# A change to a kernel

A Trainium2 kernel in Tile. Each change is traced through the code before it is run; then its result is given, and at the end why.

## The inputs

From the reference program:

~~~python
D_MODEL = 2048
BATCH = 1
SEQ = 256
DEPTH = 1
HEAD_DIM = 128
NORM_EPS = 1e-6
SB_HEADS = 8
SB_WIDTH = SB_HEADS * HEAD_DIM
SB_BLOCK = 128
CONV_WIDTH = 1024
CONV_KERNEL = 31
SGU_WIDTH = 1024
SGU_GROUPS = 8
SGU_CHUNK = 128
DIL_PATTERNS = ((128, 1), (512, 4), (2048, 16))
DIL_NGROUPS = 3
DIL_SLOTS = 8
DIL_WIDTH = DIL_SLOTS * HEAD_DIM
DIL_BLOCK = 128
N_BRANCH = 4
BRANCH_WIDTH = 1024
IN_SIZES = (SB_WIDTH, SB_WIDTH, SB_WIDTH, SB_WIDTH,
            CONV_WIDTH, CONV_WIDTH, CONV_WIDTH,
            SGU_WIDTH, SGU_WIDTH, SGU_WIDTH,
            DIL_NGROUPS * DIL_WIDTH, DIL_NGROUPS * DIL_WIDTH,
            DIL_WIDTH, DIL_WIDTH)
IN_WIDTH = 18432
kernel_name = "hybrid_sb_conv_sgu_dilated_block"
_first_inputs = setup_inputs
_narrow_inputs = setup_inputs
~~~

The reference program's inputs, by name, type and shape:

~~~text
x: float32 [1, 256, 2048]
norm_g: float32 [1, 2048]
w_in: float32 [1, 2048, 18432]
conv_w: float32 [1, 31, 1024]
conv_b: float32 [1, 1024]
conv_ln_g: float32 [1, 1024]
conv_ln_b: float32 [1, 1024]
sgu_ln_g: float32 [1, 1024]
sgu_ln_b: float32 [1, 1024]
sgu_w: float32 [1, 8, 128, 128]
sgu_b: float32 [1, 8, 128]
w_branch: float32 [1, 4, 1024, 2048]
w_gate: float32 [1, 2048, 8192]
b_gate: float32 [1, 8192]
w_out: float32 [1, 2048, 2048]
final_g: float32 [2048]
~~~

## The kernel

This version passes the check below.

~~~python
from contextlib import ExitStack
import numpy as np
import concourse.bass as bass
import concourse.tile as tile
from concourse import mybir
from concourse._compat import with_exitstack
F32 = mybir.dt.float32
F32R = mybir.dt.float32r
AF = mybir.ActivationFunctionType
ALU = mybir.AluOpType
AX = mybir.AxisListType
P = 128
S = 256
D = 2048
KD = D // P
BW = 1024
KB = BW // P
NH = 8
TAPS = 31
EPS = 1e-6
SCALE = 128 ** -0.5
NEG = -1.0e30
SPLIT_AHEAD = 300
CONV_BEHIND = 100
OFF = dict(a_q=0, a_k=1024, a_v=2048, a_g=3072, b_a=4096, b_b=5120, b_g=6144,
           c_u=7168, c_v=8192, c_g=9216, d_q=10240, d_k=13312, d_v=16384, d_g=17408)
BRANCH = dict(a=0, b=1, c=2, d=3)
def weight_plan():
    plan = []
    def t(name, i):
        plan.append(("in", OFF[name] // P + i))
    def n(name):
        for c in range(2):
            for q in range(4):
                plan.append(("inN", OFF[name] // 512 + c, q))
    def gate(b):
        for i in range(8):
            plan.append(("gate", BRANCH[b] * 16 + 2 * i))
            plan.append(("gate", BRANCH[b] * 16 + 2 * i + 1))
            plan.append(("br", BRANCH[b], i))
    n("d_v")
    for h in range(0, NH, 2):
        t("d_g", h)
        t("d_g", h + 1)
        for hh in (h, h + 1):
            for g in range(3):
                t("d_q", 8 * g + hh)
                t("d_k", 8 * g + hh)
    for i in range(8):
        t("b_a", i)
        t("b_b", i)
    gate("d")
    n("a_v")
    for h in range(0, NH, 2):
        t("a_g", h)
        t("a_g", h + 1)
        for hh in (h, h + 1):
            t("a_q", hh)
            t("a_k", hh)
    for i in range(8):
        t("b_g", i)
    gate("b")
    n("c_v")
    for i in range(8):
        t("c_u", i)
        t("c_g", i)
    gate("a")
    gate("c")
    for c in range(4):
        for q in range(4):
            plan.append(("out", c, q))
    return plan
C_ID, C_TRI, C_ONE, C_NEGM = 0, 128, 256, 384
C_N = 768
V_NG, V_BG, V_CW, V_CB, V_LG, V_LB = 0, 16, 80, 328, 336, 344
V_N = 352
@with_exitstack
def hybrid_block(ctx: ExitStack, tc, w, x, xT, vec, cst, dmask, sgu_wT, sgu_lg, sgu_lb, sgu_b, final_g, out):
    nc = tc.nc
    V, A, T = nc.vector, nc.scalar, nc.tensor
    cp = ctx.enter_context(tc.tile_pool(name="cst", bufs=1))
    big = ctx.enter_context(tc.tile_pool(name="big", bufs=1))
    y_p = ctx.enter_context(tc.tile_pool(name="y", bufs=2))
    t8_p = ctx.enter_context(tc.tile_pool(name="t8", bufs=3))
    st_p = ctx.enter_context(tc.tile_pool(name="st", bufs=3))
    sp_p = ctx.enter_context(tc.tile_pool(name="sp", bufs=5))
    ev_p = ctx.enter_context(tc.tile_pool(name="ev", bufs=2))
    qk_p = ctx.enter_context(tc.tile_pool(name="qk", bufs=6))
    sc_p = ctx.enter_context(tc.tile_pool(name="sc", bufs=3))
    sm_p = ctx.enter_context(tc.tile_pool(name="sm", bufs=4))
    ps_mm = ctx.enter_context(tc.tile_pool(name="psm", bufs=2, space=bass.MemoryType.PSUM))
    ps_2 = ctx.enter_context(tc.tile_pool(name="ps2", bufs=1, space=bass.MemoryType.PSUM))
    ps_s = ctx.enter_context(tc.tile_pool(name="pss", bufs=2, space=bass.MemoryType.PSUM))
    plan = weight_plan()
    pos = [0]
    def load_weights(expect, pieces=1, between=None):
        i = pos[0]
        assert plan[i] == expect, (plan[i], expect)
        pos[0] += 1
        st = st_p.tile([P, 2048], F32, tag="st", name="st")
        n = 2048 // pieces
        for c in range(pieces):
            nc.sync.dma_start(st[:, c * n:(c + 1) * n], w[i][:, c * n:(c + 1) * n])
            if between is not None:
                between(c)
        return st
    def split(hi, lo, src):
        A.activation(hi, src, AF.Copy)
        V.tensor_sub(lo, src, hi.bitcast(F32))
    def next_weights(expect, his=None, los=None):
        st = load_weights(expect)
        res = []
        for c in range(2):
            hi = his[c] if his else sp_p.tile([P, 1024], F32R, tag="hi", name="hi")[:]
            lo = los[c] if los else sp_p.tile([P, 1024], F32R, tag="lo", name="lo")[:]
            with tc.high_priority(SPLIT_AHEAD):
                split(hi, lo, st[:, c * 1024:(c + 1) * 1024])
            res.append((hi, lo))
        return res
    pending = []
    def later(n, fn):
        pending.append([n, fn])
    def tick():
        due = []
        for e in list(pending):
            e[0] -= 1
            if e[0] <= 0:
                pending.remove(e)
                due.append(e[1])
        for fn in due:
            fn()
    def flush():
        while pending:
            tick()
    vec_sb = cp.tile([P, V_N], F32, name="vec_sb")
    nc.scalar.dma_start(vec_sb[:, 0:V_BG], vec[:, 0:V_BG])
    cst_sb = cp.tile([P, C_N], F32, name="cst_sb")
    warm = sm_p.tile([P, 2], F32, tag="rc", bufs=1, name="warm")
    nc.gpsimd.memset(warm[:], 1.0)
    A.activation(warm[:], warm[:], AF.Copy)
    ident = cst_sb[:, C_ID:C_ID + P]
    tri = cst_sb[:, C_TRI:C_TRI + P]
    ones = cst_sb[:, C_ONE:C_ONE + P]
    negm = cst_sb[:, C_NEGM:C_NEGM + 384]
    def rsqrt(dst, src, n, shape):
        w = shape[1]
        sc = ev_p.tile([P, 2, w], F32, tag="bt" if w == S else f"rs{w}", name="rs")
        vp, sq = sc[:, 0, :], sc[:, 1, :]
        V.tensor_scalar(vp, src, 1.0 / n, EPS, op0=ALU.mult, op1=ALU.add)
        A.activation(sq, vp, AF.Sqrt)
        V.reciprocal(dst, sq)
        if shape[1] == 1:
            V.scalar_tensor_tensor(sq, dst, vp, dst, op0=ALU.mult, op1=ALU.mult)
        else:
            V.tensor_mul(sq, dst, dst)
            V.tensor_mul(sq, sq, vp)
        V.tensor_scalar(sq, sq, -0.5, 1.5, op0=ALU.mult, op1=ALU.add)
        V.tensor_mul(dst, dst, sq)
    xt = big.tile([P, KD, S], F32, tag="m16", name="xt")
    xu = [y_p.tile([P, KD, S], F32R, tag="y", name=f"xu{i}") for i in range(2)]
    xhl = big.tile([P, KD, 2 * S], F32R, tag="xhl", name="xhl")
    rstd = sm_p.tile([P, S], F32, tag="mean", bufs=1, name="rstd")
    rstd_n = cp.tile([P, 2], F32, name="rstd_n")
    def load_x(k, n):
        nc.sync.dma_start(xt[:, k:k + n, :], xT[:, k:k + n, :])
    def norm_g(k):
        return vec_sb[:, V_NG + k:V_NG + k + 1]
    def split_x(k):
        A.activation(xu[0][:, k, :], xt[:, k, :], AF.Copy, scale=norm_g(k))
        V.scalar_tensor_tensor(xu[1][:, k, :], xt[:, k, :], norm_g(k), xu[0][:, k, :].bitcast(F32),
                               op0=ALU.mult, op1=ALU.subtract)
    def make_h():
        nc.sync.dma_start(cst_sb[:], cst)
        red = ev_p.tile([P, 2, S], F32, tag="bt", name="red")
        rd2 = ev_p.tile([P, 2, S], F32, tag="bt", name="rd2")
        for q in range(4):
            if q % 2 == 0:
                xsq = t8_p.tile([P, KB, S], F32, tag="t8", name="xsq")
            part = xsq[:, 4 * (q % 2):4 * (q % 2) + 4, :]
            A.activation(part, xt[:, 4 * q:4 * q + 4, :], AF.Square)
            V.tensor_reduce((red if q < 2 else rd2)[:, q % 2, :], part.rearrange("p k t -> p t k"),
                            axis=AX.X, op=ALU.add)
        V.tensor_add(red[:], red[:], rd2[:])
        pp = ps_2.tile([P, 2, 512], F32, tag="a2", name="pp")
        pst, psn = pp[:, 0, :], pp[:, 1, :]
        T.matmul(pst[:, :S], ones, red[:, 0, :], start=True, stop=False)
        T.matmul(pst[:, :S], ones, red[:, 1, :], start=False, stop=True)
        rsqrt(rstd[:], pst[:, :S], float(D), [P, S])
        for q in range(4):
            for k in range(4 * q, 4 * q + 4):
                V.scalar_tensor_tensor(xt[:, k, :], xt[:, k, :], norm_g(k), rstd[:], op0=ALU.mult, op1=ALU.mult)
            ks = slice(4 * q, 4 * q + 4)
            split(xhl[:, ks, 0:S], xhl[:, ks, S:2 * S], xt[:, ks, :])
        for b in range(2):
            T.matmul(psn[:, b:b + 1], rstd[0:1, b * P:(b + 1) * P], ones[0:1, 0:1], start=True, stop=True)
        V.tensor_copy(rstd_n[:], psn[:, 0:2])
    def mm_t(ps, j, weights, rhs, nk):
        for k in range(nk):
            hi, lo = weights[k // 8]
            o = (k % 8) * P
            def full(start, stop):
                T.matmul(ps[:, j, :], hi[:, o:o + P], rhs[:, k, :], start=start, stop=stop)
            def half():
                T.matmul(ps[:, j, 0:S], lo[:, o:o + P], rhs[:, k, 0:S], start=False, stop=False)
            if k < nk - 1:
                full(k == 0, False)
                half()
            else:
                half()
                full(False, True)
    def unit_t(e0, e1):
        ps = ps_mm.tile([P, 2, 512], F32, tag="mm", name="ps")
        mm_t(ps, 0, next_weights(e0), xhl, KD)
        mm_t(ps, 1, next_weights(e1), xhl, KD)
        tick()
        return ps
    def evac(ps, dst):
        bt = ev_p.tile([P, 2, S], F32, tag="bt", name="bt")
        A.activation(bt[:], ps[:, :, S:2 * S], AF.Copy)
        V.tensor_add(dst, ps[:, :, 0:S], bt[:])
    def ft(name, i):
        return ("in", OFF[name] // P + i)
    def proj_t(e0, e1):
        ps = unit_t(e0, e1)
        dst = qk_p.tile([P, 2, S], F32, tag="qk", name="dst")
        evac(ps, dst[:])
        return dst
    def mm_n(ps, weights, k0, lh, first, last, tbs=(0, 1)):
        for kk in range(4):
            hi, lo = weights[kk // 2]
            o = (kk % 2) * 512
            for tb in tbs:
                st = first and kk == 0
                sp = last and kk == 3
                T.matmul(ps[:, tb, :], lh(k0 + kk, 0, tb), hi[:, o:o + 512], start=st, stop=False)
                T.matmul(ps[:, tb, :], lh(k0 + kk, 0, tb), lo[:, o:o + 512], start=False, stop=False)
                T.matmul(ps[:, tb, :], lh(k0 + kk, 1, tb), hi[:, o:o + 512], start=False, stop=sp)
    def x_lh(k, part, tb):
        return xhl[:, k, part * S + tb * P:part * S + (tb + 1) * P]
    def xu_lh(k, part, tb):
        return xu[part][:, k, tb * P:(tb + 1) * P]
    def first_weights(q, expect):
        if q == 0:
            st = load_weights(expect, 4, lambda c: load_x(2 * c, 2) if c < 2 else None)
        elif q == 1:
            st = load_weights(expect, 2, lambda c: load_x(4 + 4 * c, 4))
        else:
            st = load_weights(expect, 1, lambda c: load_x(12, 4) if q == 2 else None)
        n = 512 if q == 0 else 1024
        res = []
        for c in range(2):
            hi = sp_p.tile([P, 1024], F32R, tag="hi", name="hi")[:]
            lo = sp_p.tile([P, 1024], F32R, tag="lo", name="lo")[:]
            for o in range(0, 1024, n):
                for k in range(n // 512):
                    split_x(4 * q + 2 * c + o // 512 + k)
                split(hi[:, o:o + n], lo[:, o:o + n], st[:, c * 1024 + o:c * 1024 + o + n])
            res.append((hi, lo))
        return res
    def proj_n(name, c, step=None, first=False):
        ps = ps_mm.tile([P, 2, 512], F32, tag="mm", name="psn")
        for q in range(4):
            e = ("inN", OFF[name] // 512 + c, q)
            wts = first_weights(q, e) if first and c == 0 else next_weights(e)
            mm_n(ps, wts, 4 * q, xu_lh if first else x_lh, q == 0, q == 3)
            if q % 2:
                tick()
            if step is not None:
                step()
        if first and c == 0:
            make_h()
        return ps
    def proj_v(name, step=None, first=False):
        v = t8_p.tile([P, 2, BW], F32, tag="t8", name="v")
        for c in range(2):
            ps = proj_n(name, c, step=step, first=first)
            for tb in range(2):
                A.activation(v[:, tb, c * 512:(c + 1) * 512], ps[:, tb, :], AF.Copy,
                             scale=rstd_n[:, tb:tb + 1] if first else 1.0)
        return v
    def new_y():
        return y_p.tile([P, KB, 2 * S], F32R, tag="y", name="y")
    def put_y(y, i, n, src):
        A.activation(y[:, i:i + n, 0:S], src, AF.Copy)
        V.tensor_sub(y[:, i:i + n, S:2 * S], src, y[:, i:i + n, 0:S].bitcast(F32))
    def gate_proj(b, y, first=False, sink=None, step=None):
        bi = BRANCH[b]
        for i in range(8):
            gt = proj_t(("gate", bi * 16 + 2 * i), ("gate", bi * 16 + 2 * i + 1))
            for j in range(2):
                c = V_BG + bi * 16 + 2 * i + j
                A.activation(gt[:, j, :], gt[:, j, :], AF.Sigmoid, bias=vec_sb[:, c:c + 1])
            ps = ps_2.tile([P, 2, 512], F32, tag="a2", name="psy")
            wts = next_weights(("br", bi, i))
            for j in range(2):
                mm_t(ps, j, [wts[j]], y, KB)
            tick()
            m = merged[:, 2 * i:2 * i + 2, :]
            yt = qk_p.tile([P, 2, S], F32, tag="qk", name="yt")
            evac(ps, yt[:])
            if first:
                V.tensor_mul(m, yt[:], gt[:])
            else:
                V.tensor_mul(yt[:], yt[:], gt[:])
                if sink is None:
                    V.tensor_add(m, m, yt[:])
                else:
                    V.tensor_add(yt[:], yt[:], m)
                    sink(i, yt)
            if step is not None:
                step()
    vd = proj_v("d_v", first=True)
    nc.gpsimd.dma_start(vec_sb[:, V_BG:], vec[:, V_BG:])
    dm = big.tile([P, KD, S], F32, tag="m16", name="dm")
    dmv = dm[:].rearrange("p a b -> p (a b)")
    nc.gpsimd.dma_start(dmv[:, 0:1152], dmask)
    yd = new_y()
    def d_head(h, sg):
        e0 = sc_p.tile([P, 3, P], F32, tag="e0", bufs=1, name="e0")
        e1 = sc_p.tile([P, 3, S], F32, tag="e1", bufs=1, name="e1")
        sm = sm_p.tile([P, 16], F32, tag="sm", name="sm")
        def scores(g, qk, qs):
            s = ps_s.tile([P, 512], F32, tag="s", name="s")
            T.matmul(s[:, 0:P], qk[:, 0, 0:P], qk[:, 1, 0:P], start=True, stop=True)
            qh, ql, kh, kl = qs[0][:, 0, P:S], qs[1][:, 0, P:S], qs[0][:, 1, :], qs[1][:, 1, :]
            T.matmul(s[:, P:P + S], qh, kh, start=True, stop=False)
            T.matmul(s[:, P:P + S], qh, kl, start=False, stop=False)
            T.matmul(s[:, P:P + S], ql, kh, start=False, stop=True)
            V.tensor_tensor_reduce(e0[:, g, :], s[:, 0:P], dmv[:, g * P:(g + 1) * P], 1.0, -3.0e38,
                                   op0=ALU.add, op1=ALU.max, accum_out=sm[:, g:g + 1])
            V.tensor_tensor_reduce(e1[:, g, :], s[:, P:P + S], dmv[:, 384 + g * S:384 + (g + 1) * S], 1.0, -3.0e38,
                                   op0=ALU.add, op1=ALU.max, accum_out=sm[:, 3 + g:4 + g])
            if g == 2:
                softmax()
        def softmax():
            V.tensor_reduce(sm[:, 6:8], sm[:, 0:6].rearrange("p (b g) -> p b g", b=2), axis=AX.X, op=ALU.max)
            V.tensor_scalar(sm[:, 8:10], sm[:, 6:8], -SCALE, None, op0=ALU.mult)
            for b, e in enumerate((e0, e1)):
                A.activation(e[:], e[:], AF.Exp, bias=sm[:, 8 + b:9 + b], scale=SCALE, accum_out=sm[:, 10 + b:11 + b])
            V.reciprocal(sm[:, 12:14], sm[:, 10:12])
            for b, e in enumerate((e0, e1)):
                V.tensor_add(e[:, 0, :], e[:, 0, :], e[:, 1, :])
                V.tensor_add(e[:, 0, :], e[:, 0, :], e[:, 2, :])
                V.tensor_scalar(e[:, 0, :], e[:, 0, :], sm[:, 12 + b:13 + b], None, op0=ALU.mult)
            later(1, transpose)
        def transpose():
            pT = sc_p.tile([P, 384], F32, tag="pT", bufs=1, name="pT")
            po = ps_2.tile([P, 2, 512], F32, tag="a2", name="po")
            pp, o = po[:, 0, :], po[:, 1, :]
            T.transpose(pp[:, 0:P], e0[:, 0, :], ident)
            T.transpose(pp[:, P:2 * P], e1[:, 0, 0:P], ident)
            T.transpose(pp[:, 2 * P:3 * P], e1[:, 0, P:S], ident)
            A.activation(pT[:], pp[:, 0:384], AF.Copy)
            later(1, lambda: values(pT, o))
        def values(pT, o):
            T.matmul(o[:, 0:S], vd[:, 0, h * P:(h + 1) * P], pT[:, 0:S], start=True, stop=False)
            T.matmul(o[:, P:S], vd[:, 1, h * P:(h + 1) * P], pT[:, S:384], start=False, stop=True)
            V.tensor_mul(sg[:, h % 2, :], o[:, 0:S], sg[:, h % 2, :])
            if h % 2:
                put_y(yd, h - 1, 2, sg[:])
        for g in range(3):
            qk = proj_t(ft("d_q", 8 * g + h), ft("d_k", 8 * g + h))
            qs = [sc_p.tile([P, 2, S], F32R, tag=t, bufs=1, name=t) for t in ("e3", "e4")]
            split(qs[0][:], qs[1][:], qk[:])
            later(1, lambda g=g, qk=qk, qs=qs: scores(g, qk, qs))
    for h0 in range(0, NH, 2):
        sg = proj_t(ft("d_g", h0), ft("d_g", h0 + 1))
        A.activation(sg[:], sg[:], AF.Silu)
        d_head(h0, sg)
        d_head(h0 + 1, sg)
    glu = t8_p.tile([P, KB, S], F32, tag="t8", name="glu")
    cv = t8_p.tile([P, KB, S], F32, tag="t8", name="cv")
    taps = [(i, lag) for i in range(8) for lag in range(TAPS)]
    def conv(n):
        for _ in range(min(n, len(taps))):
            i, lag = taps.pop(0)
            t = V_CW + i * TAPS + TAPS - 1 - lag
            wc = vec_sb[:, t:t + 1]
            dst, src = cv[:, i, lag:S], glu[:, i, 0:S - lag]
            with tc.high_priority(-CONV_BEHIND):
                if lag == 0:
                    V.tensor_scalar(dst, src, wc, vec_sb[:, V_CB + i:V_CB + i + 1], op0=ALU.mult, op1=ALU.add)
                else:
                    V.scalar_tensor_tensor(dst, src, wc, dst, op0=ALU.mult, op1=ALU.add)
    for i in range(8):
        ab = proj_t(ft("b_a", i), ft("b_b", i))
        A.activation(ab[:, 1, :], ab[:, 1, :], AF.Sigmoid)
        V.tensor_mul(glu[:, i, :], ab[:, 0, :], ab[:, 1, :])
        conv(4)
    flush()
    merged = big.tile([P, KD, S], F32, tag="m16", name="merged")
    gate_proj("d", yd, first=True, step=lambda: conv(27))
    def chan_sum(src):
        red = ev_p.tile([P, 2, S], F32, tag="bt", name="red")
        V.tensor_reduce(red[:, 0, :], src.rearrange("p c t -> p t c"), axis=AX.X, op=ALU.add)
        ps = ps_2.tile([P, 2, 512], F32, tag="a2", name="pcs")
        T.matmul(ps[:, 0, 0:S], ones, red[:, 0, :], start=True, stop=True)
        return ps[:, 0, :]
    def bc8(ap):
        return ap.unsqueeze(1).to_broadcast([P, KB, S])
    def conv_norm():
        pm = chan_sum(cv[:])
        mean = sm_p.tile([P, S], F32, tag="mean", bufs=1, name="mean")
        A.activation(mean[:], pm[:, 0:S], AF.Copy, scale=1.0 / BW)
        V.tensor_sub(cv[:], cv[:], bc8(mean[:]))
        csq = t8_p.tile([P, KB, S], F32, tag="t8", name="csq")
        A.activation(csq[:], cv[:], AF.Square)
        pv = chan_sum(csq[:])
        rsqrt(mean[:], pv[:, 0:S], float(BW), [P, S])
        V.tensor_mul(cv[:], cv[:], bc8(mean[:]))
        for i in range(8):
            A.activation(cv[:, i, :], cv[:, i, :], AF.Silu, bias=vec_sb[:, V_LB + i:V_LB + i + 1],
                         scale=vec_sb[:, V_LG + i:V_LG + i + 1])
    one_r = sc_p.tile([P, 2 * P], F32R, tag="e0", bufs=1, name="one_r")
    A.activation(one_r[:], cst_sb[:, C_TRI:C_ONE + P], AF.Copy)
    tri_r, ones_r = one_r[:, 0:P], one_r[:, P:2 * P]
    va = proj_v("a_v", step=None)
    ya = new_y()
    def a_pair(h0):
        sg = proj_t(ft("a_g", h0), ft("a_g", h0 + 1))
        A.activation(sg[:], sg[:], AF.Silu)
        conv(10)
        zm = sc_p.tile([P, 2, 384], F32, tag="e1", bufs=1, name="zm")
        sph = sc_p.tile([P, 2, 384], F32R, tag="e3", bufs=1, name="sph")
        spl = sc_p.tile([P, 2, 384], F32R, tag="e4", bufs=1, name="spl")
        sp = sc_p.tile([P, 2, 384], F32, tag="e2", bufs=1, name="sp")
        def scores(j, qk):
            z = ps_s.tile([P, 512], F32, tag="s", name="z")
            T.matmul(z[:, 0:S], qk[:, 1, 0:P], qk[:, 0, :], start=True, stop=True)
            T.matmul(z[:, S:384], qk[:, 1, P:S], qk[:, 0, P:S], start=True, stop=True)
            V.scalar_tensor_tensor(zm[:, j, :], z[:, 0:384], SCALE, negm, op0=ALU.mult, op1=ALU.add)
            if j:
                A.activation(sp[:], zm[:], AF.Abs)
                A.activation(sp[:], sp[:], AF.Exp, scale=-1.0)
                A.activation(sp[:], sp[:], AF.Ln, bias=1.0)
                V.scalar_tensor_tensor(sp[:], zm[:], 0.0, sp[:], op0=ALU.max, op1=ALU.add)
                split(sph[:], spl[:], sp[:])
                later(1, sums)
        def sums():
            cc = ps_2.tile([P, 2, 512], F32, tag="a2", name="cc")
            for j in range(2):
                c = cc[:, j, :]
                T.matmul(c[:, 0:384], tri_r, sph[:, j, :], start=True, stop=False)
                T.matmul(c[:, P:S], ones_r, sph[:, j, S:384], start=False, stop=False)
                T.matmul(c[:, P:S], ones_r, spl[:, j, S:384], start=False, stop=False)
                T.matmul(c[:, 0:384], tri_r, spl[:, j, :], start=False, stop=True)
                V.tensor_sub(zm[:, j, :], zm[:, j, :], c[:, 0:384])
            A.activation(zm[:], zm[:], AF.Exp)
            later(1, lambda: values(cc[:, 0, :]))
        def values(o):
            for j in range(2):
                h = h0 + j
                T.matmul(o[:, j * S:(j + 1) * S], va[:, 0, h * P:(h + 1) * P], zm[:, j, 0:S],
                         start=True, stop=False)
                T.matmul(o[:, j * S + P:(j + 1) * S], va[:, 1, h * P:(h + 1) * P], zm[:, j, S:384],
                         start=False, stop=True)
            V.tensor_mul(sg[:], o.rearrange("p (j t) -> p j t", j=2), sg[:])
            put_y(ya, h0, 2, sg[:])
        for j in range(2):
            qk = proj_t(ft("a_q", h0 + j), ft("a_k", h0 + j))
            later(1, lambda j=j, qk=qk: scores(j, qk))
            conv(9)
    for h0 in range(0, NH, 2):
        a_pair(h0)
        if h0 == 2:
            conv_norm()
    yb = new_y()
    for i in range(0, 8, 2):
        bg = proj_t(ft("b_g", i), ft("b_g", i + 1))
        A.activation(bg[:], bg[:], AF.Silu)
        V.tensor_mul(bg[:], bg[:], cv[:, i:i + 2, :])
        put_y(yb, i, 2, bg[:])
    flush()
    gate_proj("b", yb)
    swb = t8_p.tile([P, 2, NH, P], F32, tag="t8", name="swb")
    nc.gpsimd.dma_start(swb[:, 0], sgu_wT)
    nc.gpsimd.dma_start(swb[:, 1], sgu_b.unsqueeze(0).to_broadcast([P, NH, P]))
    lgb = t8_p.tile([P, 2, BW], F32, tag="t8", name="lgb")
    nc.gpsimd.dma_start(lgb[:, 0], sgu_lg.to_broadcast([P, BW]))
    nc.gpsimd.dma_start(lgb[:, 1], sgu_lb.to_broadcast([P, BW]))
    nc.gpsimd.affine_select(swb[:, 0], swb[:, 0], pattern=[[0, NH], [1, P]], compare_op=ALU.is_ge, fill=0.0,
                            base=0, channel_multiplier=-1)
    vc = t8_p.tile([P, 2, BW], F32, tag="t8", name="vc")
    for c in range(2):
        ps = proj_n("c_v", c)
        for tb in range(2):
            A.activation(vc[:, tb, c * 512:(c + 1) * 512], ps[:, tb, :], AF.Gelu_apprx_tanh)
    mv = sm_p.tile([P, 2, 2], F32, tag="mv", bufs=1, name="mv")
    bst = sm_p.tile([P, 2, 2, 6], F32, tag="bst", bufs=1, name="bst")
    rc = sm_p.tile([P, 2], F32, tag="rc", bufs=1, name="rc")
    for tb in range(2):
        for c in range(2):
            V.bn_stats(bst[:, tb, c, :], vc[:, tb, c * 512:(c + 1) * 512])
        V.bn_aggr(mv[:, tb, :], bst[:, tb, :, :])
    rsqrt(rc[:], mv[:, :, 1], 1.0, [P, 2])
    for tb in range(2):
        V.tensor_scalar(vc[:, tb, :], vc[:, tb, :], mv[:, tb, 0:1], rc[:, tb:tb + 1],
                        op0=ALU.subtract, op1=ALU.mult)
        V.tensor_mul(vc[:, tb, :], vc[:, tb, :], lgb[:, 0, :])
        V.tensor_add(vc[:, tb, :], vc[:, tb, :], lgb[:, 1, :])
    yc = new_y()
    def c_mix(i, ug):
        pz = ps_s.tile([P, 512], F32, tag="s", name="pz")
        for tb in range(2):
            T.matmul(pz[:, tb * P:(tb + 1) * P], vc[:, tb, i * P:(i + 1) * P], swb[:, 0, i, :], start=True, stop=True)
        zt = ev_p.tile([P, 2, P], F32, tag="bt", name="zt")
        V.tensor_add(zt[:], pz[:, 0:S].rearrange("p (b t) -> p b t", b=2),
                     swb[:, 1, i, :].unsqueeze(1).to_broadcast([P, 2, P]))
        V.tensor_mul(ug[:, 0, :], ug[:, 0, :], zt[:].rearrange("p b t -> p (b t)"))
        V.tensor_mul(ug[:, 0, :], ug[:, 0, :], ug[:, 1, :])
        put_y(yc, i, 1, ug[:, 0:1, :])
    for i in range(8):
        ug = proj_t(ft("c_u", i), ft("c_g", i))
        A.activation(ug[:, 0, :], ug[:, 0, :], AF.Gelu_apprx_tanh)
        A.activation(ug[:, 1, :], ug[:, 1, :], AF.Silu)
        later(2, lambda i=i, ug=ug: c_mix(i, ug))
    gate_proj("a", ya)
    flush()
    mh = y_p.tile([P, KD, S], F32R, tag="y", name="mh")
    ml = [t8_p.tile([P, KB, S], F32R, tag="t8", name=f"ml{i}") for i in range(2)]
    def sink(i, m):
        A.activation(mh[:, 2 * i:2 * i + 2, :], m[:], AF.Copy)
        V.tensor_sub(ml[i // 4][:, 2 * (i % 4):2 * (i % 4) + 2, :], m[:], mh[:, 2 * i:2 * i + 2, :].bitcast(F32))
    gate_proj("c", yc, sink=sink)
    fg = t8_p.tile([P, D], F32, tag="t8", name="fg")
    nc.gpsimd.dma_start(fg[:], final_g.to_broadcast([P, D]))
    r = big.tile([P, 2, D], F32, tag="m16", name="r")
    ss = sm_p.tile([P, 2, 4], F32, tag="ss", bufs=1, name="ss")
    def m_lh(k, part, tb):
        t = mh if part == 0 else ml[k // 8]
        k = k if part == 0 else k % 8
        return t[:, k, tb * P:(tb + 1) * P]
    sq1 = sm_p.tile([P, 2], F32, tag="rc", bufs=1, name="sq1")
    A.activation(sq1[:], ones[:, 0:2], AF.Sqrt)
    wh = big.tile([P, 4, 2, 1024], F32R, tag="xhl", name="wh")
    wl = y_p.tile([P, 2, 2, 1024], F32R, tag="y", name="wl")
    def finish(c, ps, tb):
        cs = slice(c * 512, (c + 1) * 512)
        xr = qk_p.tile([P, 512], F32, tag="qk", name="xr")
        nc.gpsimd.dma_start(xr[:], x[tb * P:(tb + 1) * P, cs])
        V.tensor_add(xr[:], ps[:, tb, :], xr[:])
        sq = ev_p.tile([P, 512], F32, tag="bt", name="sq")
        A.activation(sq[:], xr[:], AF.Square, accum_out=ss[:, tb, c:c + 1])
        V.tensor_mul(r[:, tb, cs], xr[:], fg[:, cs])
    def store(tb):
        sr = sm_p.tile([P, 1], F32, tag="sr", bufs=2, name="sr")
        V.tensor_reduce(sr[:], ss[:, tb, :], axis=AX.X, op=ALU.add)
        rf = sm_p.tile([P, 1], F32, tag="rf", bufs=2, name="rf")
        rsqrt(rf[:], sr[:], float(D), [P, 1])
        for c in range(4):
            cs = slice(c * 512, (c + 1) * 512)
            if c == 3:
                A.activation(r[:, tb, cs], r[:, tb, cs], AF.Copy, scale=rf[:])
            else:
                V.tensor_scalar(r[:, tb, cs], r[:, tb, cs], rf[:], None, op0=ALU.mult)
            (nc.scalar if c % 2 else nc.sync).dma_start(out[tb * P:(tb + 1) * P, cs], r[:, tb, cs])
    for c in range(3):
        ps = ps_mm.tile([P, 2, 512], F32, tag="mm", name="pso")
        for q in range(4):
            mm_n(ps, next_weights(("out", c, q)), 4 * q, m_lh, q == 0, q == 3)
        for tb in range(2):
            finish(c, ps, tb)
    wts = []
    for q in range(4):
        wts.append(next_weights(("out", 3, q), his=[wh[:, q, 0, :], wh[:, q, 1, :]],
                                los=[wl[:, q, 0, :], wl[:, q, 1, :]] if q < 2 else None))
    for tb in range(2):
        ps = ps_mm.tile([P, 2, 512], F32, tag="mm", name="pso")
        for q in range(4):
            mm_n(ps, wts[q], 4 * q, m_lh, q == 0, q == 3, tbs=(tb,))
        finish(3, ps, tb)
        store(tb)
    assert pos[0] == len(plan)
def _layouts(i):
    f = np.float32
    w_in, w_gate, w_br, w_out = (np.asarray(i[n])[0] for n in ("w_in", "w_gate", "w_branch", "w_out"))
    plan = weight_plan()
    w = np.empty((len(plan), P, 2048), f)
    for n, e in enumerate(plan):
        if e[0] in ("in", "gate"):
            m = w_in if e[0] == "in" else w_gate
            w[n] = m[:, e[1] * P:(e[1] + 1) * P].reshape(KD, P, P).transpose(1, 0, 2).reshape(P, 2048)
        elif e[0] == "br":
            m = w_br[e[1]][:, e[2] * 256:(e[2] + 1) * 256]
            w[n] = m.reshape(KB, P, 2, P).transpose(1, 2, 0, 3).reshape(P, 2048)
        else:
            m = w_in if e[0] == "inN" else w_out
            m = m[e[2] * 512:(e[2] + 1) * 512, e[1] * 512:(e[1] + 1) * 512]
            w[n] = m.reshape(4, P, 512).transpose(1, 0, 2).reshape(P, 2048)
    x = np.ascontiguousarray(np.asarray(i["x"])[0])
    xT = np.ascontiguousarray(x.T.reshape(KD, P, S).transpose(1, 0, 2))
    def col(a, n):
        return np.asarray(a).reshape(n, P).T
    vec = np.concatenate([
        col(i["norm_g"], 16), col(i["b_gate"], 64),
        np.asarray(i["conv_w"])[0].reshape(TAPS, KB, P).transpose(2, 1, 0).reshape(P, KB * TAPS),
        col(i["conv_b"], 8), col(i["conv_ln_g"], 8), col(i["conv_ln_b"], 8)], axis=1).astype(f, copy=False)
    r = np.arange(P)
    s, q = r[:, None], np.arange(S)[None, :]
    negm = np.concatenate([np.where(s < q, 0.0, NEG), np.where(s + P < q[:, P:], 0.0, NEG)], axis=1)
    cst = np.concatenate([np.eye(P), r[:, None] >= r[None, :], np.ones((P, P)), negm], axis=1).astype(f)
    dm = []
    for t0, n in ((0, P), (P, S)):
        rel = (r[:, None] + t0) - np.arange(n)[None, :]
        for window, dil in ((128, 1), (512, 4), (2048, 16)):
            dm.append(np.where((rel >= 0) & (rel <= window) & (rel % dil == 0), 0.0, NEG))
    dmask = np.concatenate(dm, axis=1).astype(f)
    return dict(
        w=w, x=x, xT=xT, vec=np.ascontiguousarray(vec), cst=np.ascontiguousarray(cst), dmask=dmask,
        sgu_wT=np.ascontiguousarray(np.asarray(i["sgu_w"])[0].transpose(2, 0, 1)),
        sgu_lg=np.asarray(i["sgu_ln_g"]).reshape(1, BW), sgu_lb=np.asarray(i["sgu_ln_b"]).reshape(1, BW),
        sgu_b=np.asarray(i["sgu_b"])[0], final_g=np.asarray(i["final_g"]).reshape(1, D))
def kernel(**inputs):
    import concourse.bacc as _bacc
    from concourse.bass_utils import run_bass_kernel_spmd as _run
    nc = _bacc.Bacc("TRN2", target_bir_lowering=False, num_devices=1)
    arrays, args = {}, []
    for name, a in _layouts(inputs).items():
        a = np.ascontiguousarray(a)
        arrays[f"in_{name}_dram"] = a
        args.append(nc.dram_tensor(f"in_{name}_dram", a.shape, mybir.dt.from_np(a.dtype), kind="ExternalInput").ap())
    args.append(nc.dram_tensor("out_0_dram", (S, D), F32, kind="ExternalOutput").ap())
    with tile.TileContext(nc, schedule_with_timeline_sim=True) as tc:
        hybrid_block(tc, *args)
    r = _run(nc, [arrays], core_ids=[0])
    return r.results[0]["out_0_dram"].reshape(1, S, D)
~~~

## The check

Each version is built for the chip and then run in the instruction-level simulator with its race detector on. The run must end, and the outputs must be finite and agree with the reference within bounds. A version can fail by a data race, a semaphore race, a deadlock, NaN or inf, wrong values, a read of memory that it has not written, or a refusal by the build. The simulator fills memory that was never written with NaN and refuses most reads of bytes that still belong to an earlier tile. Tile gives a tile its slot at its first write; tiles of one tag take their slots in the order in which the code first writes them, while other ready work may be reordered; a deadlock over slots is found when the kernel is built. The race detector takes semaphore waits and drains, with what follows from them, as order. Queue order serves between TensorE's matmuls and transposes, except in the row-tile case below; on another engine it does not order a compute instruction's write after an earlier compute instruction's read, whatever the distance. It also counts as data races, when nothing orders them, two engines on one PSUM bank and 32-partition quadrant, reads included; two matmuls from different row tiles of one tiling mode into one bank and quadrant; and two Pool instructions in which different Q7 cores both read or both write the same 16 partitions, the cores being counted from each operand's start partition. A wait on an engine's compute instruction covers its earlier compute instructions. Most reads of SBUF or PSUM bytes last written under another tensor's name are refused, padding included.

## Change 1, to the kernel above

~~~diff
--- before.py
+++ after.py
@@ -34,11 +34,15 @@
             for q in range(4):
                 plan.append(("inN", OFF[name] // 512 + c, q))
     def gate(b):
-        for i in range(8):
-            plan.append(("gate", BRANCH[b] * 16 + 2 * i))
-            plan.append(("gate", BRANCH[b] * 16 + 2 * i + 1))
-            plan.append(("br", BRANCH[b], i))
+        for c in range(4):
+            for q in range(4):
+                plan.append(("gateN", BRANCH[b] * 4 + c, q))
+            for q in range(2):
+                plan.append(("brN", BRANCH[b], c, q))
     n("d_v")
+    for i in range(8):
+        t("b_a", i)
+        t("b_b", i)
     for h in range(0, NH, 2):
         t("d_g", h)
         t("d_g", h + 1)
@@ -46,10 +50,10 @@
             for g in range(3):
                 t("d_q", 8 * g + hh)
                 t("d_k", 8 * g + hh)
+    gate("d")
     for i in range(8):
-        t("b_a", i)
-        t("b_b", i)
-    gate("d")
+        t("b_g", i)
+    gate("b")
     n("a_v")
     for h in range(0, NH, 2):
         t("a_g", h)
@@ -57,30 +61,27 @@
         for hh in (h, h + 1):
             t("a_q", hh)
             t("a_k", hh)
-    for i in range(8):
-        t("b_g", i)
-    gate("b")
+    gate("a")
     n("c_v")
     for i in range(8):
         t("c_u", i)
         t("c_g", i)
-    gate("a")
     gate("c")
     for c in range(4):
         for q in range(4):
             plan.append(("out", c, q))
     return plan
-C_ID, C_TRI, C_ONE, C_NEGM = 0, 128, 256, 384
-C_N = 768
-V_NG, V_BG, V_CW, V_CB, V_LG, V_LB = 0, 16, 80, 328, 336, 344
-V_N = 352
+C_ID, C_TRI, C_ONE, C_NEGM, C_SEL = 0, 128, 256, 384, 768
+C_N = 784
+V_NG, V_CW, V_CB, V_LG, V_LB = 0, 16, 264, 272, 280
+V_N = 288
 @with_exitstack
-def hybrid_block(ctx: ExitStack, tc, w, x, xT, vec, cst, dmask, sgu_wT, sgu_lg, sgu_lb, sgu_b, final_g, out):
+def hybrid_block(ctx: ExitStack, tc, w, x, xT, vec, bg, cst, dmask, sgu_wT, sgu_lg, sgu_lb, sgu_b, final_g, out):
     nc = tc.nc
     V, A, T = nc.vector, nc.scalar, nc.tensor
     cp = ctx.enter_context(tc.tile_pool(name="cst", bufs=1))
     big = ctx.enter_context(tc.tile_pool(name="big", bufs=1))
-    y_p = ctx.enter_context(tc.tile_pool(name="y", bufs=2))
+    y_p = ctx.enter_context(tc.tile_pool(name="y", bufs=1))
     t8_p = ctx.enter_context(tc.tile_pool(name="t8", bufs=3))
     st_p = ctx.enter_context(tc.tile_pool(name="st", bufs=3))
     sp_p = ctx.enter_context(tc.tile_pool(name="sp", bufs=5))
@@ -88,6 +89,7 @@
     qk_p = ctx.enter_context(tc.tile_pool(name="qk", bufs=6))
     sc_p = ctx.enter_context(tc.tile_pool(name="sc", bufs=3))
     sm_p = ctx.enter_context(tc.tile_pool(name="sm", bufs=4))
+    gt_p = ctx.enter_context(tc.tile_pool(name="gt", bufs=2))
     ps_mm = ctx.enter_context(tc.tile_pool(name="psm", bufs=2, space=bass.MemoryType.PSUM))
     ps_2 = ctx.enter_context(tc.tile_pool(name="ps2", bufs=1, space=bass.MemoryType.PSUM))
     ps_s = ctx.enter_context(tc.tile_pool(name="pss", bufs=2, space=bass.MemoryType.PSUM))
@@ -133,7 +135,7 @@
         while pending:
             tick()
     vec_sb = cp.tile([P, V_N], F32, name="vec_sb")
-    nc.scalar.dma_start(vec_sb[:, 0:V_BG], vec[:, 0:V_BG])
+    nc.scalar.dma_start(vec_sb[:, 0:V_CW], vec[:, 0:V_CW])
     cst_sb = cp.tile([P, C_N], F32, name="cst_sb")
     warm = sm_p.tile([P, 2], F32, tag="rc", bufs=1, name="warm")
     nc.gpsimd.memset(warm[:], 1.0)
@@ -157,7 +159,8 @@
         V.tensor_scalar(sq, sq, -0.5, 1.5, op0=ALU.mult, op1=ALU.add)
         V.tensor_mul(dst, dst, sq)
     xt = big.tile([P, KD, S], F32, tag="m16", name="xt")
-    xu = [y_p.tile([P, KD, S], F32R, tag="y", name=f"xu{i}") for i in range(2)]
+    xuh = y_p.tile([P, KD, S], F32R, tag="y", name="xuh")
+    xul = [t8_p.tile([P, KB, S], F32R, tag="t8", name=f"xul{i}") for i in range(2)]
     xhl = big.tile([P, KD, 2 * S], F32R, tag="xhl", name="xhl")
     rstd = sm_p.tile([P, S], F32, tag="mean", bufs=1, name="rstd")
     rstd_n = cp.tile([P, 2], F32, name="rstd_n")
@@ -166,8 +169,8 @@
     def norm_g(k):
         return vec_sb[:, V_NG + k:V_NG + k + 1]
     def split_x(k):
-        A.activation(xu[0][:, k, :], xt[:, k, :], AF.Copy, scale=norm_g(k))
-        V.scalar_tensor_tensor(xu[1][:, k, :], xt[:, k, :], norm_g(k), xu[0][:, k, :].bitcast(F32),
+        A.activation(xuh[:, k, :], xt[:, k, :], AF.Copy, scale=norm_g(k))
+        V.scalar_tensor_tensor(xul[k // 8][:, k % 8, :], xt[:, k, :], norm_g(k), xuh[:, k, :].bitcast(F32),
                                op0=ALU.mult, op1=ALU.subtract)
     def make_h():
         nc.sync.dma_start(cst_sb[:], cst)
@@ -238,7 +241,8 @@
     def x_lh(k, part, tb):
         return xhl[:, k, part * S + tb * P:part * S + (tb + 1) * P]
     def xu_lh(k, part, tb):
-        return xu[part][:, k, tb * P:(tb + 1) * P]
+        t = xul[k // 8][:, k % 8, :] if part else xuh[:, k, :]
+        return t[:, tb * P:(tb + 1) * P]
     def first_weights(q, expect):
         if q == 0:
             st = load_weights(expect, 4, lambda c: load_x(2 * c, 2) if c < 2 else None)
@@ -283,37 +287,66 @@
     def put_y(y, i, n, src):
         A.activation(y[:, i:i + n, 0:S], src, AF.Copy)
         V.tensor_sub(y[:, i:i + n, S:2 * S], src, y[:, i:i + n, 0:S].bitcast(F32))
+    bgr = cp.tile([P, 512], F32R, name="bgr")
+    sel = cp.tile([P, 16], F32R, name="sel")
+    def gate_bias():
+        b = gt_p.tile([P, 512], F32, tag="gt", name="bg_sb")
+        nc.gpsimd.dma_start(b[:], bg)
+        A.activation(sel[:], cst_sb[:, C_SEL:C_SEL + 16], AF.Copy)
+        A.activation(bgr[:], b[:], AF.Copy)
+        V.tensor_sub(bgr[32:64, :], b[32:64, :], bgr[32:64, :].bitcast(F32))
     def gate_proj(b, y, first=False, sink=None, step=None):
         bi = BRANCH[b]
-        for i in range(8):
-            gt = proj_t(("gate", bi * 16 + 2 * i), ("gate", bi * 16 + 2 * i + 1))
-            for j in range(2):
-                c = V_BG + bi * 16 + 2 * i + j
-                A.activation(gt[:, j, :], gt[:, j, :], AF.Sigmoid, bias=vec_sb[:, c:c + 1])
-            ps = ps_2.tile([P, 2, 512], F32, tag="a2", name="psy")
-            wts = next_weights(("br", bi, i))
-            for j in range(2):
-                mm_t(ps, j, [wts[j]], y, KB)
+        def y_lh(k, part, tb):
+            return y[:, k, part * S + tb * P:part * S + (tb + 1) * P]
+        for c in range(4):
+            g = bi * 4 + c
+            ps = ps_mm.tile([P, 2, 512], F32, tag="mm", name="psg")
+            for tb in range(2):
+                T.matmul(ps[:, tb, :], sel[:, g:g + 1].to_broadcast([P, P]), bgr[:], start=True, stop=False)
+            for q in range(4):
+                mm_n(ps, next_weights(("gateN", g, q)), 4 * q, x_lh, False, q == 3)
+                if q % 2:
+                    tick()
+            gt = gt_p.tile([P, 2, 512], F32, tag="gt", name="gt")
+            A.activation(gt[:], ps[:], AF.Sigmoid)
+            psy = ps_2.tile([P, 2, 512], F32, tag="a2", name="psy")
+            for q in range(2):
+                mm_n(psy, next_weights(("brN", bi, c, q)), 4 * q, y_lh, q == 0, q == 1)
             tick()
-            m = merged[:, 2 * i:2 * i + 2, :]
-            yt = qk_p.tile([P, 2, S], F32, tag="qk", name="yt")
-            evac(ps, yt[:])
+            m = merged[:, :, c * 512:(c + 1) * 512]
             if first:
-                V.tensor_mul(m, yt[:], gt[:])
+                V.tensor_mul(m, psy[:], gt[:])
             else:
-                V.tensor_mul(yt[:], yt[:], gt[:])
-                if sink is None:
-                    V.tensor_add(m, m, yt[:])
-                else:
-                    V.tensor_add(yt[:], yt[:], m)
-                    sink(i, yt)
+                V.tensor_mul(gt[:], psy[:], gt[:])
+                V.tensor_add(m, m, gt[:])
+            if sink is not None:
+                later(1, lambda c=c: sink(c))
             if step is not None:
                 step()
     vd = proj_v("d_v", first=True)
-    nc.gpsimd.dma_start(vec_sb[:, V_BG:], vec[:, V_BG:])
+    nc.gpsimd.dma_start(vec_sb[:, V_CW:], vec[:, V_CW:])
     dm = big.tile([P, KD, S], F32, tag="m16", name="dm")
     dmv = dm[:].rearrange("p a b -> p (a b)")
     nc.gpsimd.dma_start(dmv[:, 0:1152], dmask)
+    glu = t8_p.tile([P, KB, S], F32, tag="t8", name="glu")
+    cv = t8_p.tile([P, KB, S], F32, tag="t8", name="cv")
+    taps = [(i, lag) for i in range(8) for lag in range(TAPS)]
+    def conv(n):
+        for _ in range(min(n, len(taps))):
+            i, lag = taps.pop(0)
+            t = V_CW + i * TAPS + TAPS - 1 - lag
+            wc = vec_sb[:, t:t + 1]
+            dst, src = cv[:, i, lag:S], glu[:, i, 0:S - lag]
+            with tc.high_priority(-CONV_BEHIND):
+                if lag == 0:
+                    V.tensor_scalar(dst, src, wc, vec_sb[:, V_CB + i:V_CB + i + 1], op0=ALU.mult, op1=ALU.add)
+                else:
+                    V.scalar_tensor_tensor(dst, src, wc, dst, op0=ALU.mult, op1=ALU.add)
+    for i in range(8):
+        ab = proj_t(ft("b_a", i), ft("b_b", i))
+        A.activation(ab[:, 1, :], ab[:, 1, :], AF.Sigmoid)
+        V.tensor_mul(glu[:, i, :], ab[:, 0, :], ab[:, 1, :])
     yd = new_y()
     def d_head(h, sg):
         e0 = sc_p.tile([P, 3, P], F32, tag="e0", bufs=1, name="e0")
@@ -360,36 +393,16 @@
                 put_y(yd, h - 1, 2, sg[:])
         for g in range(3):
             qk = proj_t(ft("d_q", 8 * g + h), ft("d_k", 8 * g + h))
+            conv(9)
             qs = [sc_p.tile([P, 2, S], F32R, tag=t, bufs=1, name=t) for t in ("e3", "e4")]
             split(qs[0][:], qs[1][:], qk[:])
             later(1, lambda g=g, qk=qk, qs=qs: scores(g, qk, qs))
     for h0 in range(0, NH, 2):
         sg = proj_t(ft("d_g", h0), ft("d_g", h0 + 1))
         A.activation(sg[:], sg[:], AF.Silu)
+        conv(9)
         d_head(h0, sg)
         d_head(h0 + 1, sg)
-    glu = t8_p.tile([P, KB, S], F32, tag="t8", name="glu")
-    cv = t8_p.tile([P, KB, S], F32, tag="t8", name="cv")
-    taps = [(i, lag) for i in range(8) for lag in range(TAPS)]
-    def conv(n):
-        for _ in range(min(n, len(taps))):
-            i, lag = taps.pop(0)
-            t = V_CW + i * TAPS + TAPS - 1 - lag
-            wc = vec_sb[:, t:t + 1]
-            dst, src = cv[:, i, lag:S], glu[:, i, 0:S - lag]
-            with tc.high_priority(-CONV_BEHIND):
-                if lag == 0:
-                    V.tensor_scalar(dst, src, wc, vec_sb[:, V_CB + i:V_CB + i + 1], op0=ALU.mult, op1=ALU.add)
-                else:
-                    V.scalar_tensor_tensor(dst, src, wc, dst, op0=ALU.mult, op1=ALU.add)
-    for i in range(8):
-        ab = proj_t(ft("b_a", i), ft("b_b", i))
-        A.activation(ab[:, 1, :], ab[:, 1, :], AF.Sigmoid)
-        V.tensor_mul(glu[:, i, :], ab[:, 0, :], ab[:, 1, :])
-        conv(4)
-    flush()
-    merged = big.tile([P, KD, S], F32, tag="m16", name="merged")
-    gate_proj("d", yd, first=True, step=lambda: conv(27))
     def chan_sum(src):
         red = ev_p.tile([P, 2, S], F32, tag="bt", name="red")
         V.tensor_reduce(red[:, 0, :], src.rearrange("p c t -> p t c"), axis=AX.X, op=ALU.add)
@@ -411,6 +424,19 @@
         for i in range(8):
             A.activation(cv[:, i, :], cv[:, i, :], AF.Silu, bias=vec_sb[:, V_LB + i:V_LB + i + 1],
                          scale=vec_sb[:, V_LG + i:V_LG + i + 1])
+    conv_norm()
+    flush()
+    gate_bias()
+    merged = big.tile([P, 2, D], F32, tag="m16", name="merged")
+    gate_proj("d", yd, first=True)
+    yb = new_y()
+    for i in range(0, 8, 2):
+        bg = proj_t(ft("b_g", i), ft("b_g", i + 1))
+        A.activation(bg[:], bg[:], AF.Silu)
+        V.tensor_mul(bg[:], bg[:], cv[:, i:i + 2, :])
+        put_y(yb, i, 2, bg[:])
+    flush()
+    gate_proj("b", yb)
     one_r = sc_p.tile([P, 2 * P], F32R, tag="e0", bufs=1, name="one_r")
     A.activation(one_r[:], cst_sb[:, C_TRI:C_ONE + P], AF.Copy)
     tri_r, ones_r = one_r[:, 0:P], one_r[:, P:2 * P]
@@ -419,7 +445,6 @@
     def a_pair(h0):
         sg = proj_t(ft("a_g", h0), ft("a_g", h0 + 1))
         A.activation(sg[:], sg[:], AF.Silu)
-        conv(10)
         zm = sc_p.tile([P, 2, 384], F32, tag="e1", bufs=1, name="zm")
         sph = sc_p.tile([P, 2, 384], F32R, tag="e3", bufs=1, name="sph")
         spl = sc_p.tile([P, 2, 384], F32R, tag="e4", bufs=1, name="spl")
@@ -459,19 +484,10 @@
         for j in range(2):
             qk = proj_t(ft("a_q", h0 + j), ft("a_k", h0 + j))
             later(1, lambda j=j, qk=qk: scores(j, qk))
-            conv(9)
     for h0 in range(0, NH, 2):
         a_pair(h0)
-        if h0 == 2:
-            conv_norm()
-    yb = new_y()
-    for i in range(0, 8, 2):
-        bg = proj_t(ft("b_g", i), ft("b_g", i + 1))
-        A.activation(bg[:], bg[:], AF.Silu)
-        V.tensor_mul(bg[:], bg[:], cv[:, i:i + 2, :])
-        put_y(yb, i, 2, bg[:])
     flush()
-    gate_proj("b", yb)
+    gate_proj("a", ya)
     swb = t8_p.tile([P, 2, NH, P], F32, tag="t8", name="swb")
     nc.gpsimd.dma_start(swb[:, 0], sgu_wT)
     nc.gpsimd.dma_start(swb[:, 1], sgu_b.unsqueeze(0).to_broadcast([P, NH, P]))
@@ -514,14 +530,21 @@
         A.activation(ug[:, 0, :], ug[:, 0, :], AF.Gelu_apprx_tanh)
         A.activation(ug[:, 1, :], ug[:, 1, :], AF.Silu)
         later(2, lambda i=i, ug=ug: c_mix(i, ug))
-    gate_proj("a", ya)
     flush()
     mh = y_p.tile([P, KD, S], F32R, tag="y", name="mh")
     ml = [t8_p.tile([P, KB, S], F32R, tag="t8", name=f"ml{i}") for i in range(2)]
-    def sink(i, m):
-        A.activation(mh[:, 2 * i:2 * i + 2, :], m[:], AF.Copy)
-        V.tensor_sub(ml[i // 4][:, 2 * (i % 4):2 * (i % 4) + 2, :], m[:], mh[:, 2 * i:2 * i + 2, :].bitcast(F32))
+    def sink(c):
+        pt = ps_mm.tile([P, 4, S], F32, tag="mm", name="pt")
+        for f in range(4):
+            for tb in range(2):
+                o = c * 512 + f * P
+                T.transpose(pt[:, f, tb * P:(tb + 1) * P], merged[:, tb, o:o + P], ident)
+        ks = slice(4 * c, 4 * c + 4)
+        A.activation(mh[:, ks, :], pt[:], AF.Copy)
+        kl = 4 * (c % 2)
+        V.tensor_sub(ml[c // 2][:, kl:kl + 4, :], pt[:], mh[:, ks, :].bitcast(F32))
     gate_proj("c", yc, sink=sink)
+    flush()
     fg = t8_p.tile([P, D], F32, tag="t8", name="fg")
     nc.gpsimd.dma_start(fg[:], final_g.to_broadcast([P, D]))
     r = big.tile([P, 2, D], F32, tag="m16", name="r")
@@ -533,7 +556,6 @@
     sq1 = sm_p.tile([P, 2], F32, tag="rc", bufs=1, name="sq1")
     A.activation(sq1[:], ones[:, 0:2], AF.Sqrt)
     wh = big.tile([P, 4, 2, 1024], F32R, tag="xhl", name="wh")
-    wl = y_p.tile([P, 2, 2, 1024], F32R, tag="y", name="wl")
     def finish(c, ps, tb):
         cs = slice(c * 512, (c + 1) * 512)
         xr = qk_p.tile([P, 512], F32, tag="qk", name="xr")
@@ -563,7 +585,7 @@
     wts = []
     for q in range(4):
         wts.append(next_weights(("out", 3, q), his=[wh[:, q, 0, :], wh[:, q, 1, :]],
-                                los=[wl[:, q, 0, :], wl[:, q, 1, :]] if q < 2 else None))
+                                los=[sp_p.tile([P, 1024], F32R, tag="hi", name="wl")[:] for _ in range(2)] if q < 2 else None))
     for tb in range(2):
         ps = ps_mm.tile([P, 2, 512], F32, tag="mm", name="pso")
         for q in range(4):
@@ -577,28 +599,29 @@
     plan = weight_plan()
     w = np.empty((len(plan), P, 2048), f)
     for n, e in enumerate(plan):
-        if e[0] in ("in", "gate"):
-            m = w_in if e[0] == "in" else w_gate
+        if e[0] == "in":
+            m = w_in
             w[n] = m[:, e[1] * P:(e[1] + 1) * P].reshape(KD, P, P).transpose(1, 0, 2).reshape(P, 2048)
-        elif e[0] == "br":
-            m = w_br[e[1]][:, e[2] * 256:(e[2] + 1) * 256]
-            w[n] = m.reshape(KB, P, 2, P).transpose(1, 2, 0, 3).reshape(P, 2048)
         else:
-            m = w_in if e[0] == "inN" else w_out
-            m = m[e[2] * 512:(e[2] + 1) * 512, e[1] * 512:(e[1] + 1) * 512]
+            m = {"inN": w_in, "gateN": w_gate, "out": w_out}[e[0]] if e[0] != "brN" else w_br[e[1]]
+            c, q = e[-2:]
+            m = m[q * 512:(q + 1) * 512, c * 512:(c + 1) * 512]
             w[n] = m.reshape(4, P, 512).transpose(1, 0, 2).reshape(P, 2048)
     x = np.ascontiguousarray(np.asarray(i["x"])[0])
     xT = np.ascontiguousarray(x.T.reshape(KD, P, S).transpose(1, 0, 2))
     def col(a, n):
         return np.asarray(a).reshape(n, P).T
     vec = np.concatenate([
-        col(i["norm_g"], 16), col(i["b_gate"], 64),
+        col(i["norm_g"], 16),
         np.asarray(i["conv_w"])[0].reshape(TAPS, KB, P).transpose(2, 1, 0).reshape(P, KB * TAPS),
         col(i["conv_b"], 8), col(i["conv_ln_g"], 8), col(i["conv_ln_b"], 8)], axis=1).astype(f, copy=False)
     r = np.arange(P)
     s, q = r[:, None], np.arange(S)[None, :]
     negm = np.concatenate([np.where(s < q, 0.0, NEG), np.where(s + P < q[:, P:], 0.0, NEG)], axis=1)
-    cst = np.concatenate([np.eye(P), r[:, None] >= r[None, :], np.ones((P, P)), negm], axis=1).astype(f)
+    sel = (r[:, None] == np.arange(16)) | (r[:, None] == np.arange(16) + 32)
+    cst = np.concatenate([np.eye(P), r[:, None] >= r[None, :], np.ones((P, P)), negm, sel], axis=1).astype(f)
+    bg = np.zeros((P, 512), f)
+    bg[0:16] = bg[32:48] = np.asarray(i["b_gate"])[0].reshape(16, 512)
     dm = []
     for t0, n in ((0, P), (P, S)):
         rel = (r[:, None] + t0) - np.arange(n)[None, :]
@@ -606,7 +629,7 @@
             dm.append(np.where((rel >= 0) & (rel <= window) & (rel % dil == 0), 0.0, NEG))
     dmask = np.concatenate(dm, axis=1).astype(f)
     return dict(
-        w=w, x=x, xT=xT, vec=np.ascontiguousarray(vec), cst=np.ascontiguousarray(cst), dmask=dmask,
+        w=w, x=x, xT=xT, vec=np.ascontiguousarray(vec), bg=bg, cst=np.ascontiguousarray(cst), dmask=dmask,
         sgu_wT=np.ascontiguousarray(np.asarray(i["sgu_w"])[0].transpose(2, 0, 1)),
         sgu_lg=np.asarray(i["sgu_ln_g"]).reshape(1, BW), sgu_lb=np.asarray(i["sgu_ln_b"]).reshape(1, BW),
         sgu_b=np.asarray(i["sgu_b"])[0], final_g=np.asarray(i["final_g"]).reshape(1, D))
~~~

### Trace

1. Hunks in order.
- `weight_plan`: gates become `gateN`/`brN` blocks of 512 columns; `b_a/b_b` move before the d heads; order of gates is d, b, a, c.
- Constants: `C_SEL=768`, `C_N=784`; `vec` shrinks to 288 columns; new input `bg`.
- Pools: `y_p` goes from `bufs=2` to `bufs=1`; new `gt_p` with `bufs=2`.
- `xu` becomes `xuh` (tag `y`) plus `xul[0..1]` (tag `t8`).
- New `bgr`, `sel`, `gate_bias`; `gate_proj` is token-major: `psg` (tag `mm`), `gt`, `psy` (tag `a2`), and `sink` deferred by `later(1, ...)`.
- `glu`, `cv`, `conv` move before the d heads; `conv_norm` follows them; branch b follows gate d; gate a follows the a heads.
- `merged` is `[P, 2, D]`; `sink(c)` transposes into `pt` (tag `mm`, two banks) and writes `mh` (tag `y`) and `ml` (tag `t8`).
- `wl` goes into tag `hi`; `_layouts` follows.

2. Plan against calls. Consumption is d_v, b_a/b_b, d heads, gate d, b_g, gate b, a_v, a heads, gate a, c_v, c_u/c_g, gate c, out. The plan lists the same sequence. In `_layouts`, `c, q = e[-2:]` gives the block for `("brN", b, c, q)` too, and rows `q*512` cover 1024 rows with q 0..1. `("gateN", bi*4+c, q)` reads columns `(bi*4+c)*512`, which is branch bi. These agree.

3. Tag `t8`, three slots, at the start. First writes: `xul0`, `xul1`, `xsq` (q 0,1), `xsq` (q 2,3), `v`. Does the second `xsq` hang on `xul`, which the c=1 pass still reads through `xu_lh`? No: the first `xsq` is released after its two reduces, so the third slot turns over. `v` takes it after the last reduce. Beyond the slots of their weights, which turn over, the c=1 matmuls need only the other `mm` slot, so `xul` is freed for `glu` and `cv`.

4. `csq` in `conv_norm` needs a slot while `vd` and `cv` are live. `glu` is the candidate. Taps number 8*31=248. `conv(9)` runs 4 + 24 = 28 times, 252 trips capped at 248, so all taps are issued before `conv_norm()`. `glu` is then released, and `csq` can be written.

5. Does `a2` (one slot) cross between `conv_norm` and the d tail? Head 6 has its `values` at the g=2 tick of head 7, so its `po` is done. Head 7's last `scores` is pending, and its `po` is first written in `flush()`, after `pcs` and `pv`. No crossing.

6. Gate bias. `sel[:, g:g+1].to_broadcast([P, P])` makes a stationary whose column is one at rows g and g+32; the product adds `bgr[g]` and `bgr[g+32]`, i.e. the rounded bias and its remainder. The `start=True` matmul covers a whole bank on all four quadrants. By the PSUM page of the Trainium skill, that clears the bits over that bank and then sets them, so `mm_n(..., False, ...)` accumulates. Each `tb` has its own bank. `cst_sb` is loaded with 784 columns in `make_h`, and `b` is fully written by the DMA.

7. Space: tag `y` falls by 16 KiB; `gt` adds 8 KiB, `bgr` 2 KiB, `sel` and the constants little, `vec_sb` shrinks. The net falls, so no sum is needed. PSUM is unchanged: 4 banks `mm`, 2 `a2`, 2 `s`; `pt` is 4*256*4 = 4 KiB, two banks, and each transpose output of 512 bytes stays inside one bank.

8. Tag `y`, now one slot. `xuh` to `yd`: `yd` is first written after both d_v passes are traced. `yd` to `yb`: `put_y(yb...)` comes after `gate_proj("d", yd)`. `yb` to `ya`: after gate b. `ya` to `yc`: after gate a. `yc` to `mh`: the first write of `mh` is `A.activation(mh[:, ks, :], pt[:], AF.Copy)` in `sink`, which is called inside `gate_proj("c", yc, sink=sink)`. Does it come before the last read of `yc`?

9. Run gate c. c=0: `psg0`, four `gateN`, `psy0`, tick, then `later(1, sink(0))`. c=1: `psg1` gets its bias matmuls; after q=1 the tick calls `sink(0)`. That traces the transposes into `pt0` and the copy into `mh`. `yc` is still to be read by `mm_n(psy, ..., y_lh, ...)` at c=1, 2 and 3. So `mh` cannot have its slot until the c=3 `brN` matmuls have run.

10. Can later work go round the waiting copy until `yc` is free? Tag `mm` has two slots, and its first-write order is `psg0, psg1, pt0, psg2, pt1, psg3, pt2, pt3`. `psg0` takes slot A, `psg1` slot B. `pt0` takes A after the sigmoid of `psg0`, and keeps A because its readers are the copy to `mh` and the `tensor_sub`, which itself reads `mh`. `psg2` takes B after `psg1`'s sigmoid. `pt1` takes B after `psg2`'s sigmoid, and its readers also need `mh`. Now A and B are both held.

11. `psg3` therefore waits for `pt0` or `pt1`, each waits for `mh`, and `mh` waits for `yc`'s release. Could the c=3 `brN` matmuls run without `psg3`, since they write `psy` and read only `yc` and weights? Their weights come after the eight `hi`/`lo` pieces of `gateN` c=3, in tags of five slots. Those pieces are released by matmuls into `psg3`. With `psg3` stuck, pieces 6 to 8 never get slots, so the `brN` pieces never do. The cycle closes: `psg3` -> `pt0`/`pt1` -> `mh` -> `yc` -> c=3 `brN` -> weight slots -> `psg3`. Two-slot `y` no longer exists to let `mh` take another buffer.

12. Remaining places. `ml` needs `t8` slots from `swb`, `lgb` and `vc`, all last used in `c_mix` before the `flush()`; not part of the cycle. In the last projection, `wl` takes four `hi` slots while `wh` supplies the highs, and q=2,3 need four `lo` slots of five; both fit. `wh` in tag `xhl` comes after gate c.

13. Weighing: the bias, layouts, early `t8` use and space hold on the printed lines. The cycle over tags `y`, `mm` and `hi`/`lo` does not depend on a schedule, because first-write order within each tag is fixed. The forecast is a slot deadlock in gate c, found while the kernel is built, before any value can be computed.

Verdict before the run: it deadlocks (chance of passing: 4 in 100).

### Result

The version deadlocked.

~~~text
DeadlockException: Deadlock detected!
Tile xr_11413 (needed by I-11414, InstDMACopy from kernel.py::562) is waiting for a slot of tag 'qk' of pool 'qk' (bufs=6); all of that tag's slots are held by xr_11022, xr_11028, xr_11171, xr_11177, xr_11320, xr_11326.
Tile mh_9983 (needed by I-10278, InstActivation from kernel.py::543) is waiting for a slot of tag 'y' of pool 'y' (bufs=1); all of that tag's slots are held by y_9182.
Tile psg_10644 (needed by I-10645, InstMatmult from kernel.py::306) is waiting for a slot of tag 'mm' of pool 'psm' (bufs=2); all of that tag's slots are held by pt_10269, pt_10492.
Tile st_10831 (needed by I-10832, InstDMACopy from kernel.py::105) is waiting for a slot of tag 'st' (without tag= or offset=, a tile's tag is its name) of pool 'st' (bufs=3); all of that tag's slots are held by st_10726, st_10760, st_10797.
Tile hi_10732 (needed by I-10734, InstActivation from kernel.py::110) is waiting for a slot of tag 'hi' (without tag= or offset=, a tile's tag is its name) of pool 'sp' (bufs=5); all of that tag's slots are held by hi_10649, hi_10653, hi_10683, hi_10687, hi_10728.
If the tiles on a line above must be live at the same time, raise bufs= for their tag or give some of them another tag.
  line 646, in kernel: with tile.TileContext(nc, schedule_with_timeline_sim=True) as tc:
~~~

## Trying a fix

Steps 9 to 11 found this: mh_9983 waits on y_9182, which is yc, while psg_10644 waits on pt_10269 and pt_10492, and hi_10732 finds five held slots. The repair must trace every sink after the last brN read; a second y slot would cost 16 KiB more.

~~~diff
--- before.py
+++ after.py
@@ -296,5 +296,5 @@
         A.activation(bgr[:], b[:], AF.Copy)
         V.tensor_sub(bgr[32:64, :], b[32:64, :], bgr[32:64, :].bitcast(F32))
-    def gate_proj(b, y, first=False, sink=None, step=None):
+    def gate_proj(b, y, first=False, step=None):
         bi = BRANCH[b]
         def y_lh(k, part, tb):
@@ -321,6 +321,4 @@
                 V.tensor_mul(gt[:], psy[:], gt[:])
                 V.tensor_add(m, m, gt[:])
-            if sink is not None:
-                later(1, lambda c=c: sink(c))
             if step is not None:
                 step()
@@ -544,6 +542,7 @@
         kl = 4 * (c % 2)
         V.tensor_sub(ml[c // 2][:, kl:kl + 4, :], pt[:], mh[:, ks, :].bitcast(F32))
-    gate_proj("c", yc, sink=sink)
-    flush()
+    gate_proj("c", yc)
+    for c in range(4):
+        sink(c)
     fg = t8_p.tile([P, D], F32, tag="t8", name="fg")
     nc.gpsimd.dma_start(fg[:], final_g.to_broadcast([P, D]))
~~~

The `mm` order becomes all four `psg`, then all four `pt`. No `pt` can hold a slot that `psg3` needs, so the c=3 `brN` matmuls release `yc` and `mh` gets its slot. `ml` finds `swb`, `lgb` and `vc` finished, `fg` the third slot. Space is unchanged. The remaining risk is a fault the deadlock hid, in `sel`, the bias rows or the `wl` tiles; recounting found none. Chance of passing: 88 in 100.

The patched version passed the check.

The run confirms that the patched version builds and that its values agree, the bias rows and `wl` tiles included, in the simulator; it was not run on a chip. The patch cures the fault. It gives up tracing the `pt` transposes between the blocks of gate c: the first write of each `pt` now follows that of `psg3`. Some overlap stays possible, since `pt0` may be filled once `psg2`'s sigmoid is done, while the c=3 block still runs. "The repair must trace every sink after the last brN read" is too strong: with only `pt0` traced before `psg3`, the second `mm` slot stays open.

## Why change 1 failed

The deciding rule comes from the check's text: a tile gets its slot at its first write, and tiles of one tag are first written in code order. A tile keeps its slot until its readers have run, and here those of `pt0` and `pt1` waited for `mh`, a tile of another tag. The two thus kept both `mm` slots, and the last read of `yc`, which would give `mh` its slot, could not come before `psg3` had one of them.

The starting kernel had `bufs=2`, so `mh` took the slot that `ya` left after gate a, beside `yc`. Its `sink` also read a `qk` tile and held no PSUM.

On a chip. The build stops while the instructions are being ordered, so no program exists and nothing reaches a chip.

The trace in hindsight. Steps 9 to 11 decided it, and the message bears them out.

Step 12 is false on "`swb`, `lgb` and `vc`, all last used in `c_mix`": `lgb` is last read by `V.tensor_add(vc[:, tb, :], vc[:, tb, :], lgb[:, 1, :])`, before `c_mix`. Its conclusion stands, since `lgb` is free even earlier.

The counts recheck: 28 calls of `conv(9)` give 252 against 248 taps, and `gateN` c=3 has eight `hi` pieces against five slots. The failing build stopped before any value of the bias scheme in step 6 was computed. The patched version keeps that scheme, and its values passed.

To carry over. When a tag loses slots, look for a tile of that tag whose first write comes in code order before the last read of the tile whose slot it must take; a deferred callback can hide this. Then follow which slots of any tag are kept by tiles whose readers wait for that first write, and whether the holder's last read needs one of them.
